# A change to a kernel

A Trainium2 kernel in raw Bass. Each change is traced through the code before it is run; then its result is given, and at the end why.

## The inputs

From the reference program:

~~~python
D_MODEL = 1024
BATCH = 1
SEQ = 128
DEPTH = 2
DEC_BATCH = 1
DEC_SEQ = 256
PAST_LEN = 128
F32 = jnp.float32
NEG = -1e30
GRID_W = 64
HEAD_DIM = 64
SCALE = HEAD_DIM ** -0.5
ROPE_BASE = 10000.0
EPS = 1e-6
HG_HEADS = 4
HG_DK = 64
HG_DV = 64
HG_W = HG_HEADS * HG_DK
HG_CHUNK = 16
WIN_HEADS = 6
WIN_KV = 2
WIN = 128
POOL_GROUPS = 4
POOL_GC = 64
POOL_W = POOL_GROUPS * POOL_GC
POOL_SIZES = (2, 4, 8, 16)
NA_HEADS = 4
NA_KH = 8
NA_KW = 16
NA_QW = 16
NA_SPAN = NA_QW + NA_KW
QBLK = 128
N_BRANCH = 4
BRANCH_W = (HG_W, WIN_HEADS * HEAD_DIM, POOL_W, NA_HEADS * HEAD_DIM)
MIX_W = sum(BRANCH_W)
IN_SIZES = (HG_W, HG_W, HG_W, HG_W, HG_W,
            WIN_HEADS * HEAD_DIM, WIN_KV * HEAD_DIM, WIN_KV * HEAD_DIM,
            POOL_W,
            NA_HEADS * HEAD_DIM, NA_HEADS * HEAD_DIM, NA_HEADS * HEAD_DIM)
IN_COLS = sum(IN_SIZES)
N_EXPERTS = 32
TOP_K = 4
D_EXPERT = 256
D_SHARED = 256
ROUTED_SCALE = 2.5
MOE_BLK = 128
~~~

The reference program's inputs, by name, type and shape:

~~~text
x_prompt: float32 [1, 128, 1024]
x_sample: float32 [1, 256, 1024]
cache_win_k: float32 [1, 2, 128, 2, 64]
cache_win_v: float32 [1, 2, 128, 2, 64]
cache_na_k: float32 [1, 2, 128, 4, 64]
cache_na_v: float32 [1, 2, 128, 4, 64]
state_hgrn: float32 [1, 2, 2, 4, 64, 64]
c: float32 [1, 1024]
c_ctx: float32 [1024]
w_mod: float32 [2, 1024, 6144]
b_mod: float32 [2, 6144]
norm1_g: float32 [2, 1024]
norm2_g: float32 [2, 1024]
w_in: float32 [2, 1024, 2944]
w_mgate: float32 [2, 1024, 4096]
b_mgate: float32 [2, 4096]
hg_lb: float32 [2, 2, 256]
hg_onorm: float32 [2, 64]
win_qn: float32 [2, 64]
win_kn: float32 [2, 64]
win_sink: float32 [2, 6]
pool_w: float32 [2, 4, 64, 64]
pool_scale: float32 [2, 256]
na_qn: float32 [2, 64]
na_kn: float32 [2, 64]
na_rpb: float32 [2, 4, 15, 31]
w_branch: float32 [2, 1152, 1024]
w_out: float32 [2, 1024, 1024]
w_router: float32 [2, 1024, 32]
b_router: float32 [2, 32]
w_eg: float32 [2, 32, 1024, 256]
w_eu: float32 [2, 32, 1024, 256]
w_ed: float32 [2, 32, 256, 1024]
w_sg: float32 [2, 1024, 256]
w_su: float32 [2, 1024, 256]
w_sd: float32 [2, 256, 1024]
~~~

## The kernel

This version passes the check below. Parts that the changes do not touch are left out, as marked.

~~~python
import concourse.bass as bass
from concourse import mybir
from contextlib import ExitStack
F32 = mybir.dt.float32
ALU = mybir.AluOpType
ACT = mybir.ActivationFunctionType
AX = mybir.AxisListType
P = 128
D = 1024
KC = D // P
T = 384
NT = T // P
DEPTH = 2
HD = 64
SCALE = HD ** -0.5
EPS = 1e-6
NEG = -1e30
CH = 16
TC = P // CH
NCH = T // CH
NH = 10
NE = 32
DE = 256
TOPK = 4
ROUTED_SCALE = 2.5
SLOT = KC * 512
NSLOT = 4
NJ = 48
FAR = 1 << 20
U32 = mybir.dt.uint32
I32 = mybir.dt.int32
NBANK = 4
PADU = 416
UPOS = (8, 152, 280)
NATW = 1664
SROW = 26
SM = {}
# ... lines 38 to 42 left out
SMW = _at
CN = {}
# ... lines 45 to 51 left out
CNW = _at
class Cursor:
    def __init__(self, order):
        self.order, self.at = order, 0
    def next(self):
        i = self.order[self.at]
        self.at = (self.at + 1) % len(self.order)
        return i
    def restart(self):
        self.at = 0
SLOT_ORDER = (2, 3, 0, 1) * 4 + 2 * (2, 3, 0, 1, 3, 0) + (2, 3, 0, 1) + (2, 3)
JOB_SLOTS = ((0, 1), (2, 3))
def head_place(i):
    if i < 6:
        g = i // 3
        return i % 3, 3, 0, 64 * g, 768 + 64 * g, 64 * g, 2 + i // 2, 64 * (i % 2)
    h = i - 6
    return 4 + h // 2, 6 + h // 2, 1 + h // 2, 64 * (h % 2), 1408 + 64 * h, 128 + 64 * h, 7 + h // 2, 64 * (h % 2)
BRANCH_CHUNKS = ((0, 1), (2, 3, 4), (5, 6), (7, 8))
PASSES = ((0, 2), (1, 3))
UNITS = 2 * KC
PROJ = [[(1, 0, 128), (1, 128, 128), (1, 256, 128), (1, 384, 128)],
# ... lines 74 to 78 left out
GROUPS = [(b, tr, c0, n, t) for b, groups in enumerate(PROJ) for tr, c0, n in groups
          for t in ((None,) if tr else range(NT))]
EARLY = sum(g[0] < 2 for g in GROUPS)
LATE = (len(GROUPS) - EARLY) // 2
def nat_col(c):
    if c < 1024:
        return c - 768
    return c - 1280 + 256 if c < 1920 else c - 2176 + 896
def build(nc, A, O):
    ctx = ExitStack()
    with ctx:
        def sb(name, shape):
            return ctx.enter_context(nc.sbuf_tensor(name, shape, F32))
        def sem(name):
            return ctx.enter_context(nc.semaphore(name))
# ... lines 94 to 100 left out
        mod_rows = sb("mod_rows", [P, 512])
        uT = sb("uT", [P, 2, PADU])
        yT = sb("yT", [P, 9, T])
        con = sb("con", [P, CNW])
# ... lines 105 to 111 left out
        scT = sb("scT", [P, KC, 2])
        mT = sb("mT", [P, 6, KC, 2])
# ... lines 114 to 121 left out
        def moe(*shape):
            n = shape[0] * (shape[1] if len(shape) > 1 else 1)
            x = sig[0][:, :, :].rearrange("p a b -> p (a b)")[:, lease[0]:lease[0] + n]
            lease[0] += n
            assert lease[0] <= 2 * T
            return x if len(shape) == 1 else x.rearrange("p (a b) -> p a b", b=shape[1])
# ... lines 128 to 132 left out
        def ib(name, shape, dt):
            return ctx.enter_context(nc.sbuf_tensor(name, shape, dt))
# ... lines 135 to 147 left out
        table_d = nc.dram_tensor("job_table", [P * NJ, 2], F32, kind="Internal").ap()
        h2_d = nc.dram_tensor("h2_rows", [T, D], F32, kind="Internal").ap()
        sum_d = nc.dram_tensor("expert_sums", [T, D], F32, kind="Internal").ap()
        arena = sb("arena", [P, 11520])
        used = [0]
        def new_phase():
            used[0] = 0
        def ar(*shape):
            n = 1
            for s in shape:
                n *= s
            a = arena[:, used[0]:used[0] + n]
            used[0] += n
            assert used[0] <= 11520, used[0]
            if len(shape) == 2:
                return a.rearrange("p (a b) -> p a b", b=shape[1])
            if len(shape) == 3:
                return a.rearrange("p (a b c) -> p a b c", b=shape[1], c=shape[2])
            return a
        QE, KE, QX, L, C, DD = (ar(2, T) for _ in range(6))
        S = ar(2, SROW, HD)
        kdN = ar(NT, 256)
        VX = ar(4, TC * HD)
# ... lines 171 to 193 left out
        XG = [ar(D), ar(D)]
        XT = [ar(KC, P), ar(KC, P)]
        Y = [ar(D), ar(D)]
# ... lines 197 to 199 left out
        vb = [ctx.enter_context(nc.psum_tensor(f"vb{i}", [P, 512], F32)) for i in range(NBANK)]
        ab = [ctx.enter_context(nc.psum_tensor(f"ab{i}", [P, 512], F32)) for i in range(NBANK)]
        def c_(name):
            return con[:, CN[name][0]:CN[name][1]]
        def s_(name):
            return sm[:, SM[name][0]:SM[name][1]]
        ident = c_("ident")
# ... lines 207 to 210 left out
        loaded = [sem(f"slot_loaded{i}") for i in range(NSLOT)]
        freed = [sem(f"slot_freed{i}") for i in range(NSLOT)]
        start_in = sem("start_in")
        params_in = sem("params_in")
        mod_rows_ready = sem("mod_rows_ready")
        h_scaled = sem("h_scaled")
        params_fetched = sem("params_fetch_started")
        silu_c_ready = sem("silu_c_ready")
        c_loaded = sem("c_loaded")
        x_ready = sem("x_ready")
        sq_ready = sem("sq_ready")
        h_ready = sem("h_ready")
        root_wanted = sem("root_wanted")
# ... lines 224 to 273 left out
        jobs_sp, jobs_pool, jobs_pe, jobs_act = (sem(f"job_list_ready_{e}") for e in ("sp", "pool", "pe", "act"))
# ... lines 275 to 289 left out
        def head_scales(eng, ops, k):
            c0, qn, kn, nq = ((256, "wqn", "wkn", 6), (896, "nqn", "nkn", 4))[k]
            for t in range(NT):
                X = nat[:, t, c0:c0 + 512].rearrange("p (h d) -> p h d", d=HD)
                ops.tensor_tensor(X, X, small[:, 24 * k + 8 * t:24 * k + 8 * t + 8].unsqueeze(2)
                                  .to_broadcast([P, 8, HD]), ALU.mult)
            eng.drain()
            for t in range(NT):
                X = nat[:, t, c0:c0 + 512].rearrange("p (h d) -> p h d", d=HD)
                for h0, h1, g in ((0, nq, qn), (nq, 8, kn)):
                    ops.tensor_tensor(X[:, h0:h1, :], X[:, h0:h1, :],
                                      s_(g).unsqueeze(1).to_broadcast([P, h1 - h0, HD]), ALU.mult)
        def job_pairs(eng, less=0):
            return eng.value_load(job_count[0:1, less:less + 1], min_val=T * TOPK // P // 2 - less,
                                  max_val=NJ // 2 - 2 - less)
        @block.sync
        def _(sp):
            cur = Cursor(SLOT_ORDER)
            def load(parts, s=None):
                s = cur.next() if s is None else s
                sp.wait_ge(freed[s], 1).then_inc(freed[s], -1)
                for dst, src in parts(slots[s]):
                    sp.dma_start(dst, src).then_inc(loaded[s], 32 // len(parts(slots[s])))
            with sp.Fori(0, DEPTH) as l:
                cur.restart()
                def layer(name):
                    return A[name][bass.ds(l, 1)].rearrange("l a b -> (l a) b")
                def columns(name, b, w=512):
                    load(lambda s: [(s[:, 0:KC * w].rearrange("p (c n) -> p c n", c=KC),
                                     layer(name).rearrange("(p c) n -> p c n", c=KC)[:, :, 512 * b:512 * b + w])])
                for b in range(4):
                    if b == 1:
                        sp.wait_ge(params_fetched, 1).then_inc(params_fetched, -1)
                    columns("w_mod", b)
                for b in range(6):
                    columns("w_in", b, min(512, 2944 - 512 * b))
                for b in range(4, 10):
                    columns("w_mod", b)
                for two in PASSES:
                    for nb in range(4):
                        if nb % 2 == 0:
                            def rows(s):
                                at, parts = 0, []
                                for b in two:
                                    y0, n = BRANCH_CHUNKS[b][0], len(BRANCH_CHUNKS[b])
                                    parts.append((s[:, 512 * at:512 * (at + n)].rearrange("p (c n) -> p c n", c=n),
                                                  layer("w_branch")[P * y0:P * (y0 + n), :].rearrange(
                                                      "(c p) n -> p c n", c=n)[:, :, 256 * nb:256 * nb + 512]))
                                    at += n
                                return parts
                            load(rows)
                        load(lambda s: [(s[:, 2048 * k:2048 * (k + 1)].rearrange("p (c n) -> p c n", c=KC),
                                         layer("w_mgate").rearrange("(p c) n -> p c n", c=KC)[
                                             :, :, D * b + 256 * nb:D * b + 256 * nb + 256])
                                        for k, b in enumerate(two)])
                for half in range(2):
                    load(lambda s: [(s[:, :].rearrange("p (c n) -> p c n", c=4),
                                     layer("w_out")[512 * half:512 * half + 512, :].rearrange("(c p) n -> p c n", c=4))])
                for b in range(10, 12):
                    columns("w_mod", b)
                load(lambda s: [(s[:, :].rearrange("p (c n) -> p c n", c=KC)[:, :, DE * k:DE * k + DE],
                                 layer(w).rearrange("(p c) n -> p c n", c=KC)) for k, w in enumerate(("w_sg", "w_su"))])
                load(lambda s: [(s[:, 0:2048].rearrange("p (c n) -> p c n", c=2),
                                 layer("w_sd").rearrange("(c p) n -> p c n", c=2))])
                def expert_of(j):
                    return sp.value_load(job_expert[0:1, bass.ds(j, 1)], min_val=0, max_val=NE - 1)
                def expert(name, e):
                    return A[name][bass.ds(l * NE + e, 1)].rearrange("l a b -> (l a) b")
                def ups(e, k):
                    load(lambda s: [(s[:, :].rearrange("p (c n) -> p c n", c=KC)[:, :, DE * i:DE * i + DE],
                                     expert(w, e).rearrange("(p c) n -> p c n", c=KC))
                                    for i, w in enumerate(("w_eg", "w_eu"))], JOB_SLOTS[0][k])
                def downs(e, k):
                    load(lambda s: [(s[:, 0:2048].rearrange("p (c n) -> p c n", c=2),
                                     expert("w_ed", e).rearrange("(c p) n -> p c n", c=2))], JOB_SLOTS[1][k])
                sp.wait_ge(jobs_sp, 1).then_inc(jobs_sp, -1)
                ups(expert_of(0), 0)
                ups(expert_of(1), 1)
# ... lines 368 to 373 left out
                downs(expert_of(2 * rounds + 1), 1)
            sp.wait_ge(y_ready, 1).then_inc(y_ready, -1)
            sp.dma_start(O["yT"], xT[:, :, :]).then_inc(y_stored, 16)
            sp.wait_ge(y_stored, 16)
        @block.gpsimd
        def _(pool):
            def gather(j, b):
                pool.wait_ge(xg_free, 1).then_inc(xg_free, -1)
                nc.gpsimd.tensor_copy(rows_of[b][:, :], table[:, bass.ds(j, 1), :].rearrange("p a b -> p (a b)"))
                pool.drain()
                pool.indirect_dma_start(XG[b], None, h2_d, bass.IndirectOffsetOnAxis(ap=rows_of[b][:, 0:1].bitcast(U32), axis=0),
                                        bounds_check=T - 1, oob_is_err=False).then_inc(rows_out, 16)
                pool.drain().then_inc(xg_ready, 1)
            def gather_and_add(jg, ja, b):
                nc.gpsimd.tensor_copy(sums_of[:, :], table[:, bass.ds(ja, 1), :].rearrange("p a b -> p (a b)"))
                nc.gpsimd.tensor_copy(rows_of[b][:, :], table[:, bass.ds(jg, 1), :].rearrange("p a b -> p (a b)"))
                pool.wait_ge(xg_free, 1).then_inc(xg_free, -1)
                pool.wait_ge(yj_ready, 1).then_inc(yj_ready, -1)
                pool.drain()
                pool.indirect_dma_start(XG[b], None, h2_d, bass.IndirectOffsetOnAxis(ap=rows_of[b][:, 0:1].bitcast(U32), axis=0),
                                        bounds_check=T - 1, oob_is_err=False).then_inc(rows_out, 16)
                pool.indirect_dma_start(sum_d, bass.IndirectOffsetOnAxis(ap=sums_of[:, 0:1].bitcast(U32), axis=0), Y[b], None,
                                        bounds_check=T - 1, oob_is_err=False, compute_op=ALU.add).then_inc(sums_out, 16)
                pool.drain().then_inc(xg_ready, 1)
                pool.sem_inc(yj_free, 1)
# ... lines 399 to 426 left out
        def _(pe):
            v, a, sl = Cursor(range(NBANK)), Cursor(range(NBANK)), Cursor(SLOT_ORDER)
            release = []
            def mm(out, lhsT, rhs, start, stop, last=False):
                i = nc.tensor.matmul(out, lhsT, rhs, start=start, stop=stop, skip_group_check=True)
                if release and not last:
                    i.then_inc(freed[release.pop(0)], 1)
                return i
            def group(ring, body):
                b = ring.next()
                banks, full, free = (vb, vfull, vfree) if ring is v else (ab, afull, afree)
                pe.wait_ge(free[b], 1).then_inc(free[b], -1)
                last = body(banks[b])
                last.then_inc(full[b], 1)
            def slot():
                s = sl.next()
                if s in release:
                    flush()
                pe.wait_ge(loaded[s], 32).then_inc(loaded[s], -32)
                return s, slots[s]
            def flush():
                while release:
                    pe.drain().then_inc(freed[release.pop(0)], 1)
            def run(out, pairs, chunks=False):
                for k, (x, y) in enumerate(pairs):
                    if chunks:
                        pe.wait_ge(h_ready, 1).then_inc(h_ready, -1)
                    last = mm(out, x, y, k == 0, k == len(pairs) - 1, k == len(pairs) - 1)
                return last
            def trans(bank, blocks):
                for k, x in enumerate(blocks):
                    last = nc.tensor.transpose(bank[:, P * k:P * k + P], x, ident)
                return last
            def mean_square():
                def squares(o):
                    for c in range(KC):
                        pe.wait_ge(sq_ready, 1).then_inc(sq_ready, -1)
                        last = mm(o[:, 0:T], c_("ones"), sq[:, c, :], c == 0, c == KC - 1, c == KC - 1)
                    return last
                group(a, squares)
            def wview(w, c=KC):
                return w[:, 0:c * (SLOT // c)].rearrange("p (c n) -> p c n", c=c)
            def up(b, x, w):
                pe.wait_ge(vfree[b], 1).then_inc(vfree[b], -1)
                run(vb[b][:, :], [(x(c), wview(w)[:, c, :]) for c in range(KC)]).then_inc(hid_full[b], 1)
            def hidden(b):
                pe.wait_ge(a_ready, 1).then_inc(a_ready, -1)
                group(a, lambda o: trans(o, [aa[b][:, P * f:P * f + P] for f in range(2)]))
            def down(b, w):
                pe.wait_ge(at_ready, 1).then_inc(at_ready, -1)
                wd = w[:, 0:2048].rearrange("p (c n) -> p c n", c=2)
                for n in range(2):
                    pe.wait_ge(vfree[2 + n], 1).then_inc(vfree[2 + n], -1)
                    run(vb[2 + n][:, :], [(aT[b][:, f, :], wd[:, f, 512 * n:512 * n + 512]) for f in range(2)])\
                        .then_inc(vfull[2 + n], 1)
            def turned(b):
                pe.wait_ge(xg_ready, 1).then_inc(xg_ready, -1)
                for g in range(2):
                    group(a, lambda o: trans(o, [XG[b][:, P * c:P * c + P] for c in range(4 * g, 4 * g + 4)]))
            for s in range(NSLOT):
                pe.sem_inc(freed[s], 1)
            pe.wait_ge(silu_c_ready, 1).then_inc(silu_c_ready, -1)
            with pe.Fori(0, DEPTH):
                v.restart(), a.restart(), sl.restart()
                def mod_block(b):
                    s, w = slot()
                    q = 32 * (b % 4)
                    group(a, lambda o: run(o[q:q + 2, :], [(scT[:, c, :], wview(w)[:, c, :]) for c in range(KC)]))
                    release.append(s)
                def mod_turned():
                    pe.wait_ge(mod_rows_ready, 1).then_inc(mod_rows_ready, -1)
                    group(v, lambda o: trans(o, [mod_rows[:, P * n:P * n + P] for n in range(4)]))
                block_slot = {}
                def project(i):
                    b, tr, c0, n, t = GROUPS[i]
                    if b not in block_slot:
                        block_slot[b] = slot()
                    s, w = block_slot[b]
                    width = min(512, 2944 - 512 * b)
                    wv = w[:, 0:KC * width].rearrange("p (c n) -> p c n", c=KC)
                    o0 = c0 - 512 * b
                    if tr:
                        group(a, lambda o: run(o[:, 0:T], [(wv[:, c, o0:o0 + n], hT[:, c, :]) for c in range(KC)],
                                               chunks=i == 0))
                    else:
                        group(v if c0 == 768 else a,
                              lambda o: run(o[:, 0:n], [(hT[:, c, P * t:P * t + P], wv[:, c, o0:o0 + n])
                                                        for c in range(KC)]))
                    if i + 1 == len(GROUPS) or GROUPS[i + 1][0] != b:
                        release.append(s)
                mean_square()
                for b in range(4):
                    mod_block(b)
                mod_turned()
                for i in range(EARLY):
                    project(i)
                pe.wait_ge(vproj_done, 1).then_inc(vproj_done, -1)
                for r in range(2):
                    late = EARLY + LATE * r
                    for i in range(4):
# ... lines 527 to 532 left out
                    for t in ((0, 1, 2), (0, 2, 1))[r]:
                        pe.wait_ge(vx_ready, 1).then_inc(vx_ready, -1)
                        for pr in range(2):
                            def ds(o):
                                for h2 in range(2):
                                    h = 2 * pr + h2
                                    last = mm(o[64 * h2:64 * h2 + 64, :], kdN[:, t, 64 * h:64 * h + 64], VX[:, h, :],
                                              True, True)
                                return last
# ... lines 542 to 546 left out
                            def att(o):
                                for pr in range(2):
                                    last = mm(o[:, P * pr:P * pr + P], KE[64 * h2:64 * h2 + 64, pr, P * t:P * t + P],
                                              QE[64 * h2:64 * h2 + 64, pr, P * t:P * t + P], True, True)
                                return last
                            group(v, att)
                        pe.wait_ge(att_ready, 1).then_inc(att_ready, -1)
                        def out(o):
                            for pr in range(2):
                                for h2 in range(2):
                                    q = slice(64 * h2, 64 * h2 + 64)
                                    h = 2 * pr + h2
                                    mm(o[q, P * pr:P * pr + P], nat[:, t, 64 * h:64 * h + 64], attS[:, h, :], True, False)
                                    for c in range(TC):
                                        n0 = P * t + CH * c
                                        row = TC * t + c + (t > 0) + r
                                        last = mm(o[q, P * pr + CH * c:P * pr + CH * c + CH], S[q, pr, row, :],
                                                  QX[q, pr, n0:n0 + CH], False, c == TC - 1)
                            return last
# ... lines 566 to 574 left out
                    def pmap(o):
                        for h2 in range(2):
                            q = slice(64 * h2, 64 * h2 + 64)
                            mm(o[q, 0:P], poolw[q, k, :], pl[q, k, 8:8 + P], True, True)
                            last = mm(o[q, P:T], poolw[q, k, :], pl[q, k, 152:152 + 256], True, True)
                        return last
# ... lines 581 to 590 left out
                def scores(i):
                    qc, kc, cc, p0 = head_place(i)[:4]
                    q = slice(p0, p0 + 64)
                    group(v, lambda o: mm(o[:, 0:P], qkT[q, qc, 0:P], qkT[q, kc, 0:P], True, True, True))
                    for t in (1, 2):
                        def s(o):
                            mm(o[:, 0:256], qkT[q, qc, P * t:P * t + P], qkT[q, kc, P:T], True, True)
                            return mm(o[:, 256:T], qkT[q, qc, P * t:P * t + P], kcT[q, cc, :], True, True)
                        group(v, s)
                held = {}
                def gated(two, u):
                    nb, k, n = u // 4, u // 2 % 2, u % 2
                    if u % 8 == 0:
                        held["branch"] = slot()
                    if u % 4 == 0:
                        held["gate"] = slot()
                    ys = BRANCH_CHUNKS[two[k]]
                    wm = held["gate"][1][:, 2048 * k:2048 * (k + 1)].rearrange("p (c n) -> p c n", c=KC)
                    wbv = held["branch"][1][:, :].rearrange("p (c n) -> p c n", n=512)
                    at = k * len(BRANCH_CHUNKS[two[0]])
                    col = 256 * (nb % 2) + P * n
                    group(a, lambda o: run(o[:, 0:T], [(wm[:, c, P * n:P * n + P], hT[:, c, :]) for c in range(KC)]))
                    group(v, lambda o: run(o[:, 0:T], [(wbv[:, at + j, col:col + P], yT[:, y, :])
                                                       for j, y in enumerate(ys)]))
                    if u % 4 == 3:
                        release.append(held["gate"][0])
                    if u % 8 == 7:
                        release.append(held["branch"][0])
                pe.wait_ge(yv_ready, 1).then_inc(yv_ready, -1)
                scores(0)
                for i in range(NH):
# ... lines 622 to 629 left out
                    def pv(o):
                        q = slice(op, op + 64)
                        mm(o[q, 0:P], nat[:, 0, vcol:vcol + 64], pT[i % 2][:, 0, :], True, True)
                        for t in (1, 2):
                            k0 = 1 + 3 * (t - 1)
                            last = run(o[q, P * t:P * t + P],
                                       [(nat[:, 1, vcol:vcol + 64], pT[i % 2][:, k0, :]),
                                        (nat[:, 2, vcol:vcol + 64], pT[i % 2][:, k0 + 1, :]),
                                        (vc[:, ccol:ccol + 64], pT[i % 2][:, k0 + 2, :])])
                        return last
                    group(a, pv)
                for u in range(NH, UNITS):
                    gated(PASSES[0], u)
                pe.wait_ge(ya_ready, 1).then_inc(ya_ready, -1)
                for u in range(UNITS):
                    gated(PASSES[1], u)
                flush()
                pe.wait_ge(merged_ready, 1).then_inc(merged_ready, -1)
                wo = [slot(), slot()]
                for c in range(KC):
                    group(v, lambda o: run(o[:, 0:T], [(wview(wo[k // 4][1], 4)[:, k % 4, c:D:KC], merged[:, k, :])
                                                       for k in range(KC)]))
                release.extend([wo[0][0], wo[1][0]])
# ... lines 653 to 655 left out
                def router(o):
                    for t in range(NT):
                        last = run(o[:, NE * t:NE * t + NE], [(hT[:, c, P * t:P * t + P], wr[:, c, :]) for c in range(KC)],
                                   chunks=t == 0)
                    return last
# ... lines 661 to 663 left out
                def places(o):
                    for t in range(NT):
                        run(o[:, NE * t:NE * t + NE],
                            [(c_("ones"), chosen[:, u, :]) for u in range(t)] + [(c_("before"), chosen[:, t, :])])
                    return run(o[:, NE * NT:NE * NT + NE], [(c_("ones"), chosen[:, u, :]) for u in range(NT)])
# ... lines 669 to 689 left out
                def job_slot(s):
                    pe.wait_ge(loaded[s], 32).then_inc(loaded[s], -32)
                    return s
                def job_up(b):
                    pe.wait_ge(xt_ready, 1).then_inc(xt_ready, -1)
                    s = job_slot(JOB_SLOTS[0][b])
                    up(b, lambda c: XT[b][:, c, :], slots[s])
                    release.append(s)
                def job_down(b):
                    s = job_slot(JOB_SLOTS[1][b])
                    down(b, slots[s])
                    release.append(s)
                def job_turn(b):
                    hidden(b)
                    turned(b)
# ... lines 705 to 729 left out
        def _(act):
            a = Cursor(range(NBANK))
            f = nc.scalar.activation
            def empty(body):
                b = a.next()
                act.wait_ge(afull[b], 1).then_inc(afull[b], -1)
                body(ab[b]).then_inc(afree[b], 1)
            def tell(s):
                act.drain().then_inc(s, 1)
            for b in range(NBANK):
                act.sem_inc(afree[b], 1)
            act.dma_start(cT[:, :, :], A["cT"]).then_inc(c_loaded, 16)
            act.dma_start(xT[:, :, :], A["xT"]).then_inc(start_in, 16)
            act.dma_start(con[:, :], A["con"]).then_inc(start_in, 16)
            act.wait_ge(c_loaded, 16).then_inc(c_loaded, -16)
            f(scT[:, :, :], cT[:, :, :], ACT.Silu)
            tell(silu_c_ready)
            with act.Fori(0, DEPTH) as l:
                a.restart()
                for dst, name in ((sm[:, :], "sm"), (kcT[:, :, :].rearrange("p a b -> p (a b)"), "kcT"),
                                  (vc[:, :], "vc"), (s0[:, :, :].rearrange("p a b -> p (a b)"), "s0"),
                                  (poolw[:, :, :].rearrange("p a b -> p (a b)"), "poolw")):
                    act.dma_start(dst, A[name][bass.ds(l, 1)].rearrange("l p n -> (l p) n")).then_inc(params_in, 16)
                act.dma_start(wr[:, :, :], A["w_router"][bass.ds(l, 1)].rearrange("l (p c) n -> (l p) c n", c=KC))\
                    .then_inc(params_in, 16)
                act.sem_inc(params_fetched, 1)
                def squares():
                    for c in range(KC):
                        act.wait_ge(x_ready, 1).then_inc(x_ready, -1)
                        f(sq[:, c, :], xT[:, c, :], ACT.Square).then_inc(sq_ready, 1)
                def root():
                    empty(lambda o: f(rstd[:, :], o[:, 0:T], ACT.Sqrt, bias=c_("eps"), scale=1.0 / D))
                    tell(root_ready)
                def shift(k):
                    for c in range(KC):
                        act.wait_ge(h_scaled, 1).then_inc(h_scaled, -1)
                        f(hT[:, c, 0:P], hT[:, c, 0:P], ACT.Identity, bias=mT[:, 3 * k, c, 0:1])
                        f(hT[:, c, P:T], hT[:, c, P:T], ACT.Identity, bias=mT[:, 3 * k, c, 1:2]).then_inc(h_ready, 1)
                squares()
                root()
                act.wait_ge(f_ready, 1).then_inc(f_ready, -1)
                act.dma_start(table_d.rearrange("(p j) w -> p (j w)", j=NJ), table[:, :, :].rearrange("p a b -> p (a b)"))\
                    .then_inc(table_cleared, 16)
                f(lbw[:, 1:3, :], lbw[:, 1:3, :], ACT.Exp).then_inc(logf_ready, 1)
                def mod_row(b):
                    q = 32 * (b % 4)
                    empty(lambda o: f(mod_rows[q:q + 2, :], o[q:q + 2, :], ACT.Copy))
                for b in range(4):
                    mod_row(b)
                tell(mod_rows_ready)
                shift(0)
                for dst, fn in ((qT, ACT.Copy), (sig[0], ACT.Sigmoid), (sig[1], ACT.Sigmoid)):
                    for pr in range(2):
                        empty(lambda o: f(dst[:, pr, :], o[:, 0:T], fn))
                tell(gates_in)
                def projected(i):
                    _, tr, c0, n, t = GROUPS[i]
                    if c0 in (1024, 1152):
                        empty(lambda o: f(gT[:, (c0 - 1024) // P, :], o[:, 0:T], ACT.Silu))
                    elif tr:
                        k = (c0 - 1920) // P
                        def padded(o):
                            f(uT[:, k, 8:8 + P], o[:, 0:P], ACT.Copy)
                            return f(uT[:, k, 152:152 + 256], o[:, P:T], ACT.Copy)
                        empty(padded)
                    else:
                        empty(lambda o: f(nat[:, t, nat_col(c0):nat_col(c0) + n], o[:, 0:n], ACT.Copy))
# ... lines 797 to 825 left out
                act.wait_ge(root_wanted, 1).then_inc(root_wanted, -1)
                f(small[:, 0:48], small[:, 0:48], ACT.Sqrt, bias=c_("eps"), scale=1.0 / HD).then_inc(root_ready, 1)
                act.wait_ge(bias_wanted, 1).then_inc(bias_wanted, -1)
                for h in range(4):
# ... lines 830 to 849 left out
                def exps(i):
                    act.wait_ge(exp_wanted, 1).then_inc(exp_wanted, -1)
                    s, k = sP[i % 2], 8 * (i % 2)
                    for t, (c0, n) in enumerate(((0, P), (P, T), (P + T, T))):
                        f(s[:, c0:c0 + n], s[:, c0:c0 + n], ACT.Exp, bias=sbig[:, k + t:k + t + 1],
                          accum_out=sbig[:, 16 + k + t:16 + k + t + 1])
                    f(sbig[:, 32 + k:32 + k + 3], sbig[:, k:k + 3], ACT.Exp, bias=s_("sink")[:, i:i + 1])
                    tell(exp_ready)
                def gates(two, u):
                    act.wait_ge(gb_free, 1).then_inc(gb_free, -1)
                    col = two[u // 2 % 2] * KC + 2 * (u // 4) + u % 2
                    empty(lambda o: f(gb[u % 2], o[:, 0:T], ACT.Sigmoid, bias=s_("bmg")[:, col:col + 1]))
                    tell(gb_ready)
                exps(0)
                for i in range(NH):
# ... lines 865 to 868 left out
                    if i + 1 < NH:
                        exps(i + 1)
                    gates(PASSES[0], i)
                    yc, op = head_place(i)[6:]
                    empty(lambda o: f(yT[op:op + 64, yc, :], o[op:op + 64, 0:T], ACT.Copy))
                tell(ya_ready)
                for u in range(NH, UNITS):
                    gates(PASSES[0], u)
                for u in range(UNITS):
                    gates(PASSES[1], u)
                squares()
                root()
                shift(1)
                mod_row(10)
                mod_row(11)
                tell(mod_rows_ready)
                empty(lambda o: f(sc[:, :, :], o[:, 0:NT * NE].rearrange("p (a b) -> p a b", b=NE), ACT.Sigmoid))
                tell(sc_ready)
# ... lines 887 to 892 left out
                def silus(b):
                    act.wait_ge(hid_full[b], 1).then_inc(hid_full[b], -1)
                    f(si[b], vb[b][:, 0:DE], ACT.Silu).then_inc(si_ready, 1)
                def transposed(b):
                    empty(lambda o: f(aT[b], o[:, 0:DE].rearrange("p (a b) -> p a b", b=P), ACT.Copy))
                    tell(at_ready)
                def turned(b):
                    for g in range(2):
                        empty(lambda o: f(XT[b][:, 4 * g:4 * g + 4, :], o[:, :].rearrange("p (a b) -> p a b", b=P), ACT.Copy))
                    act.drain().then_inc(xt_ready, 1)
                    tell(xg_free)
# ... lines 904 to 924 left out
        def _(dve):
            v = Cursor(range(NBANK))
            vec = nc.vector
            def settle():
                dve.drain()
            def tell(s):
                dve.drain().then_inc(s, 1)
            def empty(body):
                b = v.next()
                dve.wait_ge(vfull[b], 1).then_inc(vfull[b], -1)
                body(vb[b]).then_inc(vfree[b], 1)
            for b in range(NBANK):
                dve.sem_inc(vfree[b], 1)
            dve.sem_inc(fin_stored, 16)
            for b in range(2):
                dve.sem_inc(gb_free, 1)
            vec.memset(mod_rows[:, :], 0.0)
            vec.memset(sbr[:, :, :], NEG)
            for b in range(2):
                dve.sem_inc(xg_free, 1)
                dve.sem_inc(yj_free, 1)
            dve.wait_ge(start_in, 32).then_inc(start_in, -32)
            for t in range(NT):
                vec.tensor_copy(entry[:, t, :, 0].bitcast(U32), c_("token")[:, t:t + 1].to_broadcast([P, TOPK]))
            dve.drain().then_inc(x_ready, KC)
            with dve.Fori(0, DEPTH) as l:
                v.restart()
                vec.memset(uT[:, :, :], 0.0)
                vec.memset(table[:, :, 0].bitcast(I32), FAR)
                vec.memset(table[:, :, 1], 0.0)
                dve.wait_ge(params_in, 96).then_inc(params_in, -96)
                lbr = s_("lb").rearrange("p (a b) -> p a b", b=4)
                mx, e0, e1, su, c1, lbv = (lbw[:, k, :] for k in range(6))
                vec.tensor_tensor(mx, lbr[:, 0, :], lbr[:, 1, :], ALU.max)
# ... lines 959 to 974 left out
                settle()
                vec.tensor_copy(lbl[:, 0, :], lb[:, bass.ds(l, 1), :].rearrange("p a b -> p (a b)"))
                settle()
                vec.tensor_scalar(lbl[:, 1, :], lbl[:, 0, :], -1.0, 1.0, ALU.mult, ALU.add)
                def modulated(b0, n):
                    def add(o):
                        rows = o[:, :].rearrange("p (n x) -> p n x", x=P)
                        for b in range(b0, b0 + n):
                            q, at = 32 * (b % 4), 4 * (b % 2)
                            bias = s_("bmod")[:, 8 * b:8 * b + 8].rearrange("p (a g) -> p a g", g=2)
                            last = vec.tensor_tensor(mT[:, b // 2, at:at + 4, :], rows[:, :, q:q + 2], bias, ALU.add)
                        return last
                    empty(add)
                def scales(k):
                    settle()
                    vec.scalar_tensor_tensor(modA[:, k, :, :], mT[:, 3 * k + 1, :, :], 1.0,
                                             s_(("g1", "g2")[k]).unsqueeze(2).to_broadcast([P, KC, 2]), ALU.add, ALU.mult)
                def inverse_root():
                    dve.wait_ge(root_ready, 1).then_inc(root_ready, -1)
                    vec.reciprocal(rstd[:, :], rstd[:, :])
                    settle()
                def norm(k):
                    for c in range(KC):
                        for g, (t0, t1) in enumerate(((0, P), (P, T))):
                            last = vec.scalar_tensor_tensor(hT[:, c, t0:t1], xT[:, c, t0:t1], modA[:, k, c, g:g + 1],
                                                            rstd[:, t0:t1], ALU.mult, ALU.mult)
                        last.then_inc(h_scaled, 1)
                inverse_root()
                modulated(0, 4)
                scales(0)
                settle()
                norm(0)
                for t in range(NT):
                    empty(lambda o: vec.tensor_copy(nat[:, t, 0:256], o[:, 0:256]))
                tell(vproj_done)
                dve.wait_ge(gates_in, 1).then_inc(gates_in, -1)
# ... lines 1011 to 1020 left out
                    vec.tensor_tensor_scan(flat(C), c_("first"), flat(L), 0.0, ALU.mult, ALU.add)
# ... lines 1022 to 1128 left out
                for t in range(NT):
                    X = nat[:, t, 256:768]
                    if t > 0:
                        R = tmp[:, 0:512]
# ... lines 1133 to 1144 left out
                        X = R
# ... lines 1146 to 1175 left out
                def normalised(i):
                    dve.wait_ge(exp_ready, 1).then_inc(exp_ready, -1)
                    s, k = sP[i % 2], 8 * (i % 2)
                    vec.tensor_tensor(sbig[:, 48:51], sbig[:, 16 + k:19 + k], sbig[:, 32 + k:35 + k], ALU.add)
                    settle()
                    vec.reciprocal(sbig[:, 52:55], sbig[:, 48:51])
                    settle()
                    for t, (c0, n) in enumerate(((0, P), (P, T), (P + T, T))):
                        vec.tensor_scalar(s[:, c0:c0 + n], s[:, c0:c0 + n], sbig[:, 52 + t:53 + t], None, ALU.mult)
                    tell(p_ready)
                def gated(p, u):
                    m, g = merged[:, 2 * (u // 4) + u % 2, :], gb[u % 2]
                    dve.wait_ge(gb_ready, 1).then_inc(gb_ready, -1)
                    if p == 0 and u // 2 % 2 == 0:
                        empty(lambda o: vec.tensor_tensor(m, o[:, 0:T], g, ALU.mult))
                    else:
                        empty(lambda o: vec.tensor_tensor(g, o[:, 0:T], g, ALU.mult))
                        settle()
                        vec.tensor_tensor(m, m, g, ALU.add)
                    tell(gb_free)
# ... lines 1196 to 1200 left out
                        normalised(i + 1)
                    gated(0, i)
                dve.wait_ge(s_free, 1).then_inc(s_free, -1)
                dve.wait_ge(s_free, 1).then_inc(s_free, -1)
                for u in range(NH, UNITS):
                    gated(0, u)
                for u in range(UNITS):
                    gated(1, u)
                tell(merged_ready)
                def residual(s):
                    for c in range(KC):
                        def add(o):
                            vec.scalar_tensor_tensor(xT[:, c, 0:P], o[:, 0:P], mT[:, s, c, 0:1], xT[:, c, 0:P],
                                                     ALU.mult, ALU.add)
                            return vec.scalar_tensor_tensor(xT[:, c, P:T], o[:, P:T], mT[:, s, c, 1:2], xT[:, c, P:T],
                                                            ALU.mult, ALU.add)
                        empty(add)
                        tell(x_ready)
# ... lines 1219 to 1299 left out
                def weighted(b, g):
                    dve.wait_ge(si_ready, 1).then_inc(si_ready, -1)
                    vec.scalar_tensor_tensor(aa[b], vb[b][:, DE:2 * DE], g, si[b], ALU.mult, ALU.mult)\
                        .then_inc(vfree[b], 1)
                    tell(a_ready)
                def out_rows(dst):
                    for n in range(2):
                        dve.wait_ge(vfull[2 + n], 1).then_inc(vfull[2 + n], -1)
                        vec.tensor_copy(dst[:, 512 * n:512 * n + 512], vb[2 + n][:, :]).then_inc(vfree[2 + n], 1)
# ... lines 1309 to 1315 left out
                def job_rows(b):
                    dve.wait_ge(yj_free, 1).then_inc(yj_free, -1)
                    out_rows(Y[b])
                    tell(yj_ready)
# ... lines 1320 to 1331 left out
_OUTS = [("yT", (P, KC, T)), ("wk", (DEPTH, P, 128)), ("wv", (DEPTH, P, 128)), ("nk", (DEPTH, P, 256)),
# ... lines 1333 to 1335 left out
    con = np.zeros((P, CNW), np.float32)
    def put(name, x):
        con[:, CN[name][0]:CN[name][1]] = np.asarray(x, np.float32).reshape(P, -1)
# ... lines 1339 to 1366 left out
        for at, n in ((8, P), (152, 256)):
# ... lines 1368 to 1379 left out
def kernel(**inputs):
# ... lines 1381 to 1384 left out
    L_ = DEPTH
    def pc(x):
        return x.reshape(x.shape[:-1] + (P, KC))
    def cp(x):
        return np.swapaxes(x.reshape(x.shape[:-1] + (-1, P)), -1, -2)
    def rows(x):
        return np.broadcast_to(x[:, None, :], (L_, P, x.shape[-1]))
    x = np.concatenate([a["x_prompt"][0], a["x_sample"][0]], axis=0)
# ... lines 1393 to 1399 left out
    h["sm"] = np.concatenate([
        pc(a["norm1_g"]), pc(a["norm2_g"]),
        np.repeat(bm.reshape(L_, P, 48), 2, axis=-1),
        cp(a["b_mgate"]),
        np.tile(a["hg_onorm"], (1, 2))[:, :, None],
# ... lines 1405 to 1420 left out
    arrays, A, O = {}, {}, {}
    for k, arr in h.items():
        arr = np.ascontiguousarray(arr)
        arrays["in_" + k] = arr
        A[k] = nc.dram_tensor("in_" + k, arr.shape, mybir.dt.from_np(arr.dtype), kind="ExternalInput").ap()
    for k, shape in _OUTS:
        O[k] = nc.dram_tensor("out_" + k, shape, F32, kind="ExternalOutput").ap()
# ... lines 1428 to 1436 left out
~~~

## The check

Each version is built for the chip and then run in the instruction-level simulator with its race detector on. The run must end, and the outputs must be finite and agree with the reference within bounds. A version can fail by a data race, a semaphore race, a deadlock, NaN or inf, wrong values, a read of memory that it has not written, or a refusal by the build. The simulator fills memory that was never written with NaN and refuses most reads of bytes that still belong to an earlier tile. The race detector takes semaphore waits and drains, with what follows from them, as order. Queue order serves between TensorE's matmuls and transposes, except in the row-tile case below; on another engine it does not order a compute instruction's write after an earlier compute instruction's read, whatever the distance. It also counts as data races, when nothing orders them, two engines on one PSUM bank and 32-partition quadrant, reads included; two matmuls from different row tiles of one tiling mode into one bank and quadrant; and two Pool instructions in which different Q7 cores both read or both write the same 16 partitions, the cores being counted from each operand's start partition. A wait on an engine's compute instruction covers its earlier compute instructions. Most reads of SBUF or PSUM bytes last written under another tensor's name are refused, padding included.

## Change 1, to the kernel above

~~~diff
--- before.py
+++ after.py
@@ -59,7 +59,7 @@
         return i
     def restart(self):
         self.at = 0
-SLOT_ORDER = (2, 3, 0, 1) * 4 + 2 * (2, 3, 0, 1, 3, 0) + (2, 3, 0, 1) + (2, 3)
+SLOT_ORDER = (2, 3, 0, 1) * 3 + 2 * ((2, 3, 0, 1, 3, 0) + (2, 3, 0, 1)) + (2, 3)
 JOB_SLOTS = ((0, 1), (2, 3))
 def head_place(i):
     if i < 6:
@@ -214,6 +214,7 @@
         params_in = sem("params_in")
         mod_rows_ready = sem("mod_rows_ready")
         h_scaled = sem("h_scaled")
+        rows_cleared = sem("mod_rows_cleared")
         params_fetched = sem("params_fetch_started")
         silu_c_ready = sem("silu_c_ready")
         c_loaded = sem("c_loaded")
@@ -299,6 +300,9 @@
                 for h0, h1, g in ((0, nq, qn), (nq, 8, kn)):
                     ops.tensor_tensor(X[:, h0:h1, :], X[:, h0:h1, :],
                                       s_(g).unsqueeze(1).to_broadcast([P, h1 - h0, HD]), ALU.mult)
+        assert DEPTH == 2
+        def if_next(eng, l):
+            return eng.Fori(0, DEPTH - 1 - l)
         def job_pairs(eng, less=0):
             return eng.value_load(job_count[0:1, less:less + 1], min_val=T * TOPK // P // 2 - less,
                                   max_val=NJ // 2 - 2 - less)
@@ -310,22 +314,27 @@
                 sp.wait_ge(freed[s], 1).then_inc(freed[s], -1)
                 for dst, src in parts(slots[s]):
                     sp.dma_start(dst, src).then_inc(loaded[s], 32 // len(parts(slots[s])))
+            def columns(name, l, b, w=512):
+                load(lambda s: [(s[:, 0:KC * w].rearrange("p (c n) -> p c n", c=KC),
+                                 A[name][bass.ds(l, 1)].rearrange("l (p c) n -> (l p) c n", c=KC)[
+                                     :, :, 512 * b:512 * b + w])])
+            for b in range(4):
+                columns("w_mod", 0, b)
             with sp.Fori(0, DEPTH) as l:
                 cur.restart()
                 def layer(name):
                     return A[name][bass.ds(l, 1)].rearrange("l a b -> (l a) b")
-                def columns(name, b, w=512):
-                    load(lambda s: [(s[:, 0:KC * w].rearrange("p (c n) -> p c n", c=KC),
-                                     layer(name).rearrange("(p c) n -> p c n", c=KC)[:, :, 512 * b:512 * b + w])])
-                for b in range(4):
+                for b in range(6):
                     if b == 1:
                         sp.wait_ge(params_fetched, 1).then_inc(params_fetched, -1)
-                    columns("w_mod", b)
-                for b in range(6):
-                    columns("w_in", b, min(512, 2944 - 512 * b))
+                    columns("w_in", l, b, min(512, 2944 - 512 * b))
                 for b in range(4, 10):
-                    columns("w_mod", b)
+                    columns("w_mod", l, b)
                 for two in PASSES:
+                    if two == PASSES[1]:
+                        with if_next(sp, l):
+                            for b in range(4):
+                                columns("w_mod", DEPTH - 1, b)
                     for nb in range(4):
                         if nb % 2 == 0:
                             def rows(s):
@@ -346,7 +355,7 @@
                     load(lambda s: [(s[:, :].rearrange("p (c n) -> p c n", c=4),
                                      layer("w_out")[512 * half:512 * half + 512, :].rearrange("(c p) n -> p c n", c=4))])
                 for b in range(10, 12):
-                    columns("w_mod", b)
+                    columns("w_mod", l, b)
                 load(lambda s: [(s[:, :].rearrange("p (c n) -> p c n", c=KC)[:, :, DE * k:DE * k + DE],
                                  layer(w).rearrange("(p c) n -> p c n", c=KC)) for k, w in enumerate(("w_sg", "w_su"))])
                 load(lambda s: [(s[:, 0:2048].rearrange("p (c n) -> p c n", c=2),
@@ -485,17 +494,21 @@
                     group(a, lambda o: trans(o, [XG[b][:, P * c:P * c + P] for c in range(4 * g, 4 * g + 4)]))
             for s in range(NSLOT):
                 pe.sem_inc(freed[s], 1)
+            def mod_block(b):
+                s, w = slot()
+                q = 32 * (b % 4)
+                group(a, lambda o: run(o[q:q + 2, :], [(scT[:, c, :], wview(w)[:, c, :]) for c in range(KC)]))
+                release.append(s)
+            def mod_turned():
+                pe.wait_ge(mod_rows_ready, 1).then_inc(mod_rows_ready, -1)
+                group(v, lambda o: trans(o, [mod_rows[:, P * n:P * n + P] for n in range(4)]))
             pe.wait_ge(silu_c_ready, 1).then_inc(silu_c_ready, -1)
-            with pe.Fori(0, DEPTH):
+            for b in range(4):
+                mod_block(b)
+            mod_turned()
+            flush()
+            with pe.Fori(0, DEPTH) as l:
                 v.restart(), a.restart(), sl.restart()
-                def mod_block(b):
-                    s, w = slot()
-                    q = 32 * (b % 4)
-                    group(a, lambda o: run(o[q:q + 2, :], [(scT[:, c, :], wview(w)[:, c, :]) for c in range(KC)]))
-                    release.append(s)
-                def mod_turned():
-                    pe.wait_ge(mod_rows_ready, 1).then_inc(mod_rows_ready, -1)
-                    group(v, lambda o: trans(o, [mod_rows[:, P * n:P * n + P] for n in range(4)]))
                 block_slot = {}
                 def project(i):
                     b, tr, c0, n, t = GROUPS[i]
@@ -515,9 +528,6 @@
                     if i + 1 == len(GROUPS) or GROUPS[i + 1][0] != b:
                         release.append(s)
                 mean_square()
-                for b in range(4):
-                    mod_block(b)
-                mod_turned()
                 for i in range(EARLY):
                     project(i)
                 pe.wait_ge(vproj_done, 1).then_inc(vproj_done, -1)
@@ -640,6 +650,12 @@
                     group(a, pv)
                 for u in range(NH, UNITS):
                     gated(PASSES[0], u)
+                flush()
+                with if_next(pe, l):
+                    for b in range(4):
+                        mod_block(b)
+                    mod_turned()
+                    flush()
                 pe.wait_ge(ya_ready, 1).then_inc(ya_ready, -1)
                 for u in range(UNITS):
                     gated(PASSES[1], u)
@@ -744,6 +760,13 @@
             act.wait_ge(c_loaded, 16).then_inc(c_loaded, -16)
             f(scT[:, :, :], cT[:, :, :], ACT.Silu)
             tell(silu_c_ready)
+            def mod_row(b):
+                q = 32 * (b % 4)
+                empty(lambda o: f(mod_rows[q:q + 2, :], o[q:q + 2, :], ACT.Copy))
+            act.wait_ge(rows_cleared, 1).then_inc(rows_cleared, -1)
+            for b in range(4):
+                mod_row(b)
+            tell(mod_rows_ready)
             with act.Fori(0, DEPTH) as l:
                 a.restart()
                 for dst, name in ((sm[:, :], "sm"), (kcT[:, :, :].rearrange("p a b -> p (a b)"), "kcT"),
@@ -771,12 +794,6 @@
                 act.dma_start(table_d.rearrange("(p j) w -> p (j w)", j=NJ), table[:, :, :].rearrange("p a b -> p (a b)"))\
                     .then_inc(table_cleared, 16)
                 f(lbw[:, 1:3, :], lbw[:, 1:3, :], ACT.Exp).then_inc(logf_ready, 1)
-                def mod_row(b):
-                    q = 32 * (b % 4)
-                    empty(lambda o: f(mod_rows[q:q + 2, :], o[q:q + 2, :], ACT.Copy))
-                for b in range(4):
-                    mod_row(b)
-                tell(mod_rows_ready)
                 shift(0)
                 for dst, fn in ((qT, ACT.Copy), (sig[0], ACT.Sigmoid), (sig[1], ACT.Sigmoid)):
                     for pr in range(2):
@@ -874,6 +891,10 @@
                 tell(ya_ready)
                 for u in range(NH, UNITS):
                     gates(PASSES[0], u)
+                with if_next(act, l):
+                    for b in range(4):
+                        mod_row(b)
+                    tell(mod_rows_ready)
                 for u in range(UNITS):
                     gates(PASSES[1], u)
                 squares()
@@ -944,9 +965,22 @@
                 dve.sem_inc(xg_free, 1)
                 dve.sem_inc(yj_free, 1)
             dve.wait_ge(start_in, 32).then_inc(start_in, -32)
+            tell(rows_cleared)
             for t in range(NT):
                 vec.tensor_copy(entry[:, t, :, 0].bitcast(U32), c_("token")[:, t:t + 1].to_broadcast([P, TOPK]))
             dve.drain().then_inc(x_ready, KC)
+            def mod_part(b):
+                return mT[:, b // 2, 4 * (b % 2):4 * (b % 2) + 4, :]
+            def mod_row(o, b):
+                q = 32 * (b % 4)
+                return o[:, :].rearrange("p (n x) -> p n x", x=P)[:, :, q:q + 2]
+            def modulated_first():
+                def copies(o):
+                    for b in range(4):
+                        last = vec.tensor_copy(mod_part(b), mod_row(o, b))
+                    return last
+                empty(copies)
+            modulated_first()
             with dve.Fori(0, DEPTH) as l:
                 v.restart()
                 vec.memset(uT[:, :, :], 0.0)
@@ -978,11 +1012,9 @@
                 vec.tensor_scalar(lbl[:, 1, :], lbl[:, 0, :], -1.0, 1.0, ALU.mult, ALU.add)
                 def modulated(b0, n):
                     def add(o):
-                        rows = o[:, :].rearrange("p (n x) -> p n x", x=P)
                         for b in range(b0, b0 + n):
-                            q, at = 32 * (b % 4), 4 * (b % 2)
                             bias = s_("bmod")[:, 8 * b:8 * b + 8].rearrange("p (a g) -> p a g", g=2)
-                            last = vec.tensor_tensor(mT[:, b // 2, at:at + 4, :], rows[:, :, q:q + 2], bias, ALU.add)
+                            last = vec.tensor_tensor(mod_part(b), mod_row(o, b), bias, ALU.add)
                         return last
                     empty(add)
                 def scales(k):
@@ -1000,7 +1032,8 @@
                                                             rstd[:, t0:t1], ALU.mult, ALU.mult)
                         last.then_inc(h_scaled, 1)
                 inverse_root()
-                modulated(0, 4)
+                first = mT[:, 0:2, :, :].rearrange("p a b g -> p (a b g)")
+                vec.tensor_tensor(first, first, s_("bmod")[:, 0:32], ALU.add)
                 scales(0)
                 settle()
                 norm(0)
@@ -1204,6 +1237,8 @@
                 dve.wait_ge(s_free, 1).then_inc(s_free, -1)
                 for u in range(NH, UNITS):
                     gated(0, u)
+                with if_next(dve, l):
+                    modulated_first()
                 for u in range(UNITS):
                     gated(1, u)
                 tell(merged_ready)
~~~

### Trace

1. Hunks in order.
   - `SLOT_ORDER` is re-cut.
   - A semaphore `rows_cleared` is added.
   - `if_next` is a per-engine `Fori(0, DEPTH - 1 - l)`.
   - SP: `columns` takes `l`. Blocks 0-3 of `w_mod` load before the loop for layer 0, and between the passes for layer 1. The `params_fetched` wait moves to the second `w_in` load.
   - PE: `mod_block` and `mod_turned` move out. They run before the loop with `flush()`, and inside `if_next` after pass 0 (rings a and v).
   - ACT: `mod_row` moves the same way, behind `rows_cleared`.
   - DVE: `tell(rows_cleared)` and `modulated_first` (copies of vb into `mT[:, 0:2]`) are added, and the bias add becomes an in-place add on `first`.

2. Slot count. The loop loads 6 `w_in` + 6 `w_mod` = 12, then pass 0 with 2 branch + 4 gate = 6, then 4 `w_mod`, pass 1 with 6, `w_out` 2, `w_mod` 2, shared 2: 34 in all. The new tuple has 12 + 20 + 2 = 34. Positions 12-17 are 2,3,0,1,3,0 (pass 0), 18-21 are 2,3,0,1 (mod blocks), 22-27 are pass 1, 28-31 are 2,3,0,1 (`w_out`, mod 10 and 11), and 32-33 are 2,3. Before the loop both cursors take 2,3,0,1, and `cur.restart()` and `sl.restart()` realign them. The counts agree.

3. Do `freed` and `loaded` balance when the inner loop runs and when it does not? Before the loop each `freed` is 1, SP takes all four, and PE returns 2, 3 and 0 through `mm`'s pop and 1 through `flush()`. In layer 0, pass 0 releases slot 2 at u=7, 3 at u=3 and 11, 0 at u=7 and 15, and 1 at u=15. The new `flush()` stands outside `if_next`, so `release` is empty on entry, and the second `flush()` empties it on exit. If the body is skipped in layer 1, SP skips the four loads and PE skips the four `slot()` calls. Each `freed` is then 1 or on its way to 1 for pass 1. The Python list matches on both paths.

4. Do the bank rings agree? On ring a, PE issues pass-0 gates, four mod groups, then pass-1 gates, and ACT consumes `gates(PASSES[0], ...)`, four `mod_row`, `gates(PASSES[1], ...)`. Four groups on four banks leave the position unchanged. On ring v, PE issues pass 0, one transpose group, pass 1, and DVE runs `gated(0, u)`, `modulated_first()`, `gated(1, u)`. Between the loop top and that point ring v is rotated by one against the earlier version, on both sides alike. By the MoE part the total is the same again. A skipped trip leaves bank numbers static, and each bank has its own `vfree`/`vfull`.

5. Can the start deadlock? SP loads four blocks with no wait but `freed`. PE waits on `silu_c_ready`, which ACT gives after `c_loaded`. ACT then waits on `rows_cleared`, which DVE gives after `start_in` reaches 32, and both of those DMAs are issued before ACT blocks. PE's transposes wait on `mod_rows_ready`, and DVE's `modulated_first` waits on vfull[0]. ACT's `params_fetched` now comes after its first `mod_row` calls, but SP asks for it only inside the loop. The chain has no cycle.

6. Is `ident` in SBUF when the early transpose reads it? `con` arrives under `start_in`. `tell(rows_cleared)` comes after DVE's wait for 32, ACT waits on it, and PE waits on ACT's `mod_rows_ready`, so the read is covered. The same chain covers `vec.memset(mod_rows[:, :], 0.0)`, which precedes the drain in `tell`.

7. Does ACT overwrite `mod_rows` while PE still transposes it? Each later `mod_row` first waits on afull from a mod block issued after the earlier `mod_turned`. The Trainium skill's PSUM page says matmuls start and complete in program order, so that increment covers the transposes. This holds for blocks 4 on, for the four blocks between the passes, and for 10 and 11.

8. Between the passes DVE overwrites `mT[:, 0:2]`. Who still reads it? ACT's `shift(0)` reads part 0. DVE later passes `dve.wait_ge(gates_in, 1)`, and `tell(gates_in)` drains ACT after `shift(0)`. `scales(0)` on DVE reads part 1, and `settle()` follows it. `shift(1)` and `scales(1)` read parts 3 and 4. The printed residual takes its index as an argument and its call is left out, but the gate blocks map to parts 2 and 5.

9. Is the bias add ordered and laid out correctly? The copies into `mT` are followed by `inverse_root()`, which ends in `settle()`, so the in-place add reads settled bytes. The Trainium skill's VectorE page warns that same-engine read-after-write needs more than queue order, and here a drain supplies it. Block b lands at flat offset 16*(b//2) + 8*(b%2) = 8b, which is its `bmod` column, over 32 columns. `sm` then holds the current layer after `params_in`. `scales(0)` begins with `settle()`. ACT reads part 0 only after `h_scaled`.

10. Which waits left with the removed blocks? DVE lost its vfull wait between `inverse_root` and `norm(0)`. `norm(0)` overwrites `hT`, which PE read in the previous layer. `root_ready` comes from ACT after the `mean_square` group, whose last matmul follows all earlier PE work, so that still orders it. ACT's later writes into `sig` sit behind `h_scaled` and afull of `project`. PE lost a `mod_rows_ready` wait, but `project(0)` takes `h_ready` per chunk.

11. New operands: `modulated_first` copies fp32 from PSUM to SBUF on VectorE with [P,4,2] on both sides, which is legal. `"l (p c) n -> (l p) c n"` is the form `w_router` already uses. `scT` is never rewritten in the printed lines, so the next layer's product may use it.

12. Could `Fori(0, DEPTH - 1 - l)` misbehave at zero trips? The Trainium skill does not say. Were one trip run in layer 1 on all four engines, they would still match, and `mT[:, 0:2]` would have no later reader among the printed lines. Whether the builder accepts the bound is not shown.

13. Weighing: no fault was followed to a failure. The riskiest new access is the early transpose through `ident` and the cleared `mod_rows`. It is closed by `tell(rows_cleared)` placed after the `start_in` wait. The next riskiest is the overwrite of `mT[:, 0:2]` between the passes, closed by `gates_in` and `settle()`. The forecast is a pass, with the register loop bound as the remaining doubt.

Verdict before the run: it passes the check (chance of passing: 85 in 100).

### Result

The version passed the check.

## Why change 1 passed

A near version failed with a data race:

~~~text
RaceCondition: Single-core race (core 0)
READ(con) without proper synchronization with prior op WRITE(con) that updates None to 32, but this READ only waited on None >= 0. The prior op is SDMA packets on HWDGE queue of Activation (qActDynamicHW) engines 0,1,2,3,4,5,6,7,8,9,10,11,12,13,14,15 (#2 on engine 0).
Prior Instruction I-2671 : ACT DMACopy out=[dt.float32@con_set:[[3516, 128], [1, 3516]]] in=[dt.float32@in_con_set:[[3516, 128], [1, 3516]]] queue=qActDynamicHW mode=Copy oob_is_err=True cce_op=AluOpType.bypass single_packet=False ant_dge_precooked=True  update:S[start_in]+=16
[cut]
~~~

From that version to this one:

~~~diff
--- before.py
+++ after.py
@@ -961,5 +961,4 @@
                 dve.sem_inc(gb_free, 1)
             vec.memset(mod_rows[:, :], 0.0)
-            tell(rows_cleared)
             vec.memset(sbr[:, :, :], NEG)
             for b in range(2):
@@ -967,4 +966,5 @@
                 dve.sem_inc(yj_free, 1)
             dve.wait_ge(start_in, 32).then_inc(start_in, -32)
+            tell(rows_cleared)
             for t in range(NT):
                 vec.tensor_copy(entry[:, t, :, 0].bitcast(U32), c_("token")[:, t:t + 1].to_broadcast([P, TOPK]))
~~~

The riskiest move puts the first `mod_turned()` before the loop. Its transposes read `ident`, a slice of `con`, which a DMA on ACT's queue fills under `start_in`.

In the kernel before the change, `mean_square()` came first. Its `sq_ready` waits follow ACT's squares, which wait on `x_ready`, and DVE gives that only after `dve.wait_ge(start_in, 32)`. The early transposes no longer have that chain.

What replaces it is the place of `tell(rows_cleared)`, directly after the wait for 32, the sum of the `xT` and `con` increments. ACT waits on `rows_cleared` before its first `mod_row`, and PE waits on `mod_rows_ready` before it transposes. The same drain covers the memset of `mod_rows`.

The near version gave `rows_cleared` after the memset but before the `start_in` wait. Its message reports a READ of `con` that "only waited on None >= 0" against the DMA that updates to 32. The reader is cut off; it is likely PE's transpose through `ident`.

The deciding rule comes from the message and the Trainium skill's DMA page: only the full completion count shows that the data has landed.

The trace in hindsight. The forecast was right. Step 6 decided it: it asked whether `ident` is loaded and closed the question with the `start_in` wait before `tell(rows_cleared)`, exactly the order the near version lacks. Recounted: 34 slots in the loop body against 12 + 20 + 2, releases of slot 3 at u=3 and 11, 0 and 2 at u=7, 0 and 1 at u=15, and 32 columns in `first`. Step 12 left open whether the builder accepts `Fori(0, DEPTH - 1 - l)` and runs no trip in layer 1; the pass settles acceptance by the builder and a correct simulated run. Steps 8 and 11 rested partly on left-out lines (the residual call, other uses of `mT` and `scT`); the pass shows no conflict there in the simulator. Chip behaviour is not run.

To carry over. When work moves ahead of a loop, list every constant it reads, such as a transpose's identity, and check that the signal releasing it is given after the wait on the full count of that constant's DMA, not merely after a memset.
